# A change to a kernel

A Trainium2 kernel in Tile for eight cores. Each change is traced through the code before it is run; then its result is given, and at the end why.

## The inputs

From the reference program:

~~~python
D_MODEL = 1024
BATCH = 1
SEQ = 1024
DEPTH = 1
CHUNK = 64
HG_HEADS = 8
HG_DK = 64
HG_DV = 64
HG_WIDTH = HG_HEADS * HG_DK
CONV_WIDTH = 512
CONV_K = 3
N_BRANCH = 2
PEER_HEADS = 8
PEER_NKEYS = 128
PEER_N = PEER_NKEYS * PEER_NKEYS
PEER_QDIM = 256
PEER_HALF = PEER_QDIM // 2
PEER_TOPK = 16
PEER_BLOCK = 128
EPS = 1e-6
IN_SPLITS = [HG_WIDTH] * 4 + [CONV_WIDTH] * 3 + [N_BRANCH * D_MODEL]
IN_COLS = sum(IN_SPLITS)
kernel_name = "hybrid_hgrn2_shortconv_peer_block"
_drawn_inputs = setup_float32
def setup_float32(seed: int = 0) -> dict:
    key = jax.random.key(0)
    ks = jax.random.split(key, 18)
    f32 = jnp.float32
    nrm = lambda k, shape, scale: jax.random.normal(k, shape, f32) * scale
    gain = lambda k, shape: 1.0 + 0.02 * jax.random.normal(k, shape, f32)
    return {
        "x": jax.random.normal(ks[0], (BATCH, SEQ, D_MODEL), f32),
        "norm_mix_g": gain(ks[1], (DEPTH, D_MODEL)),
        "w_in": nrm(ks[2], (DEPTH, D_MODEL, IN_COLS), D_MODEL ** -0.5),
        "hg_lb_logits": nrm(ks[3], (DEPTH + 1, HG_WIDTH), 0.1),
        "hg_out_norm_g": gain(ks[4], (DEPTH, HG_WIDTH)),
        "conv_w": nrm(ks[5], (DEPTH, CONV_K, CONV_WIDTH), CONV_K ** -0.5),
        "w_branch_hg": nrm(ks[6], (DEPTH, HG_WIDTH, D_MODEL), HG_WIDTH ** -0.5),
        "w_branch_conv": nrm(ks[7], (DEPTH, CONV_WIDTH, D_MODEL), CONV_WIDTH ** -0.5),
        "w_out": nrm(ks[8], (DEPTH, D_MODEL, D_MODEL), D_MODEL ** -0.5),
        "norm_ffn_g": gain(ks[9], (DEPTH, D_MODEL)),
        "peer_w_query": nrm(ks[10], (DEPTH, D_MODEL, PEER_HEADS * PEER_QDIM), D_MODEL ** -0.5),
        "peer_keys1": nrm(ks[11], (DEPTH, PEER_HEADS, PEER_NKEYS, PEER_HALF), PEER_HALF ** -0.5),
        "peer_keys2": nrm(ks[12], (DEPTH, PEER_HEADS, PEER_NKEYS, PEER_HALF), PEER_HALF ** -0.5),
        "peer_u": nrm(ks[13], (DEPTH, PEER_N, D_MODEL), D_MODEL ** -0.5),
        "peer_v": nrm(ks[14], (DEPTH, PEER_N, D_MODEL), PEER_HEADS ** -0.5),
        "norm_final_g": gain(ks[15], (D_MODEL,)),
    }
def setup_float32(seed=0):
    import zlib
    import numpy as np
    out = dict(_drawn_inputs(seed))
    spreads = {}
    factors = {'hg_lb_logits': 4.449,
     'hg_out_norm_g': 11.979,
     'norm_final_g': 23.435,
     'norm_ffn_g': 10.985}
    for name, (base, spread) in spreads.items():
        noise = np.random.default_rng([zlib.crc32(name.encode()), seed]).standard_normal(out[name].shape)
        drawn = base * np.exp(spread * noise) if base else spread * noise
        out[name] = __import__('jax').numpy.asarray(drawn.astype(out[name].dtype))
    for name, factor in factors.items():
        out[name] = (out[name] * factor).astype(out[name].dtype)
    return out
def setup_inputs():
    return {k: jnp.asarray(v).astype(jnp.bfloat16) for k, v in setup_float32(0).items()}
~~~

## The kernel

This version passes the check below. Parts that the changes do not touch are left out, as marked.

~~~python
import contextlib
import numpy as np
import ml_dtypes
import concourse.bass as bass
from concourse import mybir
from concourse.kernels.custom_comms.mesh import (
    tile_mesh_allgather_device,
    tile_mesh_alltoall_device,
    tile_mesh_reducescatter_device,
)
F32 = mybir.dt.float32
F16 = mybir.dt.float16
BF = mybir.dt.bfloat16
# ... lines 14 to 19 left out
EPS = 1e-6
TG = 16
def input_shard_spec():
    return {
        "x": (None, ALL8, None),
        "peer_u": (None, ALL8, None),
        "peer_v": (None, ALL8, None),
        "conv_w": (None, None, ALL8),
        "hg_lb_logits": (None, ALL8),
        "hg_out_norm_g": (None, ALL8),
    }
def kernel(tc, ins, outs):
    nc = tc.nc
    out = outs[0]
# ... lines 34 to 46 stand in the diff
    code = np.concatenate([[a * 16 + b for b in range(na[a])] for a in range(16)]).astype(np.int32)
    c_code = nc.inline_tensor(np.tile(code[None], (128, 8)), name="c_code")
    c_blk = nc.inline_tensor(np.kron(np.eye(32), np.ones((4, 4))).astype(np.float32), name="c_blk")
    c_avg = nc.inline_tensor((np.kron(np.eye(2), np.ones((64, 64))) / 64).astype(ml_dtypes.bfloat16), name="c_avg")
    es = contextlib.ExitStack()
    with es:
        cst = es.enter_context(tc.sbuf_pool(name="cst", bufs=1))
        big = es.enter_context(tc.sbuf_pool(name="big", bufs=1))
        p1 = contextlib.ExitStack()
        w1 = p1.enter_context(tc.sbuf_pool(name="w1", bufs=1))
        hp = contextlib.ExitStack()
        H = hp.enter_context(tc.sbuf_pool(name="hg", bufs=1, side="right"))
        pps = contextlib.ExitStack()
        ps = pps.enter_context(tc.psum_pool(name="ps1", bufs=5))
        ptu_pool = pps.enter_context(tc.psum_pool(name="ptu1", bufs=2))
        pst = pps.enter_context(tc.psum_pool(name="pst1", bufs=1))
        win = ins["w_in"]
        x2 = big.tile([128, 1024], F32, name="x2")
        h2own = big.tile([128, 8, 128], F16, name="h2own")
        kT = big.tile([128, 16, 128], BF, name="kT")
        xo = w1.tile([128, 1024], BF, name="xo")
        nc.sync.dma_start(out=xo[:], in_=ins["x"][0, :, :])
        hto_inst = None
        def load_const(src, shape, dt, pool=cst, eng=None):
            t = pool.tile(shape, dt, name=src.name + "_sb")
            i_ = (eng or nc.sync).dma_start(out=t[:], in_=src[:, :])
            if hto_inst is not None:
                after(i_, hto_inst)
            return t
# ... lines 76 to 105 stand in the diff
        nc.scalar.activation(xn[:].bitcast(BF), xo[:], AF.Square, scale=1.0 / 32, accum_out=ss[:])
        dve_order = contextlib.ExitStack()
        dve_order.enter_context(tc.manual_schedule(engines={mybir.EngineType.DVE}))
        nc.scalar.activation(ss[:], ss[:], AF.Sqrt, bias=epsd[:])
# ... lines 110 to 124 stand in the diff
            for a in range(2):
                cc.wait_inc(cc.sems[a], 16, acquire=[hTs[a][:]])
        dve_order.close()
        nc.gpsimd.iota(iota4[:], [[0, 4], [1, 128]], base=0, channel_multiplier=0)
# ... lines 129 to 141 stand in the diff
        for a in range(2):
            i_ = nc.sync.dma_start(out=wgc[:, :, a * 128:(a + 1) * 128],
                                   in_=win[0, :, bass.ds(pid * 128 + (3584 + a * 1024), 128)].rearrange("(k p) n -> p k n", p=128))
            after(i_, hto_inst)
        for q in range(4):
            rs_ = slice(q * 2, q * 2 + 2)
            i_ = nc.sync.dma_start(out=wab[0:64, rs_, :], in_=ins["w_branch_hg"][0].rearrange("(r p) n -> p r n", p=64)[:, rs_, :])
# ... lines 149 to 199 stand in the diff
        nc.scalar.activation(lf[:], sg[:], AF.Ln, scale=lb[:, 2:3], bias=lb[:, 1:2])
        nc.vector.tensor_scalar(kk[:], sg[:], lb[:, 3:4], lb[:, 2:3], ALU.mult, ALU.add)
        nc.vector.tensor_tensor_scan(b[:], rst_sb[:], lf[:], 0.0, ALU.mult, ALU.add)
        b32 = b[:].rearrange("p (c t) -> p c t", t=32)
        b16 = b[:].rearrange("p (c t) -> p c t", t=16)
        eb = H.tile([128, 512], F32, name="eb")
        d1 = H.tile([128, 512], F32, name="d1", tag="T3")
        d2 = H.tile([128, 512], F32, name="d2", tag="T4")
        d3 = H.tile([128, 512], F32, name="d3", tag="T1")
        e3 = H.tile([128, 512], F32, name="e3", tag="T5")
# ... lines 210 to 217 stand in the diff
        for tt in range(8):
            for k in range(8):
                nc.tensor.matmul(pv[:, tt * 64:(tt + 1) * 64], hTk(k, tt), wc[:, k, 384:448], start=(k == 0), stop=(k == 7))
        nc.scalar.copy(v[:].rearrange("p a b -> p (a b)"), pv[:])
        for j in range(4):
            nc.gpsimd.tensor_copy(vm[32 * j:32 * j + 32, :, j, :], v[32 * j:32 * j + 32, :, :])
# ... lines 224 to 270 stand in the diff
            for h in range(2):
                for j in range(4):
                    nc.tensor.matmul(pu[h * 64:h * 64 + 64, :, 4 * j:4 * j + 4].rearrange("p e c -> p c e"), kdT[:, j, h, :],
# ... lines 274 to 285 stand in the diff
            n, a = i // 2, i % 2
            p = p if p is not None else ptu_pool.tile([128, 512], F32, name="p_g", tag="tu")
# ... lines 288 to 344 stand in the diff
        nc.tensor.matmul(pss[:], avg[:], osq[:], start=True, stop=True)
        gate1 = branch_gate(1, pg1, range(4, 8))
        nc.scalar.activation(ro[:], pss[:], AF.Ln, bias=epsb[:])
        nc.scalar.activation(ro[:], ro[:], AF.Exp, scale=-0.5)
        gate1()
        act_order.close()
        for h in range(2):
            hs = slice(h * 64, h * 64 + 64)
            nc.vector.tensor_mul(Y[0:64, h * 4:(h + 1) * 4, :].rearrange("p a b -> p (a b)"), mo[hs, :], ro[hs, :])
        branch_gate(2)()
        gs_last = branch_gate(3)()
        with tc.collective(replica_groups=GROUPS, shared_outs=[gR[:], Yr[:]], sems=2) as cc:
            cc.remote_dma_broadcast_einops(Yr[:], Y[:], remote_sem=cc.sems[0], rearrange="R p S f -> S p R f")
            cc.remote_dma_broadcast_einops(gR[:].rearrange("p r a t -> p r (a t)"), gS[:].rearrange("p r a t -> p r (a t)"),
# ... lines 359 to 378 stand in the diff
            after(i_, hto_inst)
        gff = w1.tile([128, 1024], BF, name="gff", tag="mg")
        after(nc.sync.dma_start(out=gff[:], in_=ins["norm_ffn_g"][0, :].partition_broadcast(128)), hto_inst)
        ksts = []
        for g in range(2):
            kst = w1.tile([128, 8, 128], BF, name="kst", bufs=2)
            after(nc.sync.dma_start(out=kst[:], in_=ins["peer_keys%d" % (g + 1)][0].rearrange("h n c -> n h c")), hto_inst)
            ksts.append(kst)
        hp.close()
        ma_first = None
        mgT = w1.tile([128, 8, 128], F16, name="mgT", tag="Y")
        for n in range(2):
            pa = ps.tile([128, 4, 128], F32, name="p_ma", tag="mm")
            pb = ps.tile([128, 4, 128], F32, name="p_mb", tag="mm")
            for j in range(4):
                cs = slice((n * 4 + j) * 128, (n * 4 + j + 1) * 128)
                for r in range(8):
                    mi_ = nc.tensor.matmul(pa[:, j, :], wab[0:64, r, cs], Yr[0:64, r, :], start=(r == 0), stop=(r == 7))
                    ma_first = ma_first or mi_
                    nc.tensor.matmul(pb[:, j, :], wab[64:128, r, cs], Yr[64:128, r, :], start=(r == 0), stop=(r == 7))
            t1 = w1.tile([128, 4, 128], F16, name="m1", bufs=2)
            t2 = w1.tile([128, 4, 128], F16, name="m2", bufs=2)
            nc.vector.scalar_tensor_tensor(t1[:], gR[:, n * 4:(n + 1) * 4, 0, :], 1.0, pa[:], ALU.add, ALU.mult)
            nc.vector.scalar_tensor_tensor(t2[:], gR[:, n * 4:(n + 1) * 4, 1, :], 1.0, pb[:], ALU.add, ALU.mult)
            nc.vector.tensor_add(mgT[:, n * 4:(n + 1) * 4, :], t1[:], t2[:])
        xss = cst.tile([128, 2], F32, name="xss")
# ... lines 405 to 411 stand in the diff
            for n in range(2):
# ... lines 413 to 419 stand in the diff
        with tc.manual_schedule(engines={ACT}):
            with tc.issue_after(gs_last.ins):
                nc.scalar.preload_act_table_set("sqrt_and_others")
            for n in range(2):
                sl = slice(n * 512, (n + 1) * 512)
                nc.vector.scalar_tensor_tensor(x2[:, sl], pxs[n][:], 0.5, xo[:, sl], ALU.mult, ALU.add)
                nc.scalar.activation(h2[:, sl].bitcast(BF), x2[:, sl], AF.Square, scale=1.0 / 32, accum_out=xss[:, n:n + 1])
            nc.vector.tensor_add(xss[:, 0:1], xss[:, 0:1], xss[:, 1:2])
            nc.scalar.activation(xss[:, 0:1], xss[:, 0:1], AF.Sqrt, bias=epsd[:])
        nc.vector.reciprocal(xss[:, 0:1], xss[:, 0:1])
        h2Ts = [big.tile([128, 8, 4, 128], F16, name="h2T%d" % a, tag="hT%d" % a) for a in range(2)]
        with tc.collective(replica_groups=GROUPS, shared_outs=[t[:] for t in h2Ts], sems=2) as cc:
            for n in range(2):
                sl = slice(n * 512, (n + 1) * 512)
# ... lines 434 to 440 stand in the diff
            for n in range(2):
                cc.wait_inc(cc.sems[n], 16, acquire=[h2Ts[n][:]])
        nrm.close()
        pe_order.close()
        wqs = es.enter_context(tc.sbuf_pool(name="wqs", bufs=1, side="right", reuse_waits="tile"))
        WV = wqs.tile([128, 8, 2048], BF, name="WV", tag="WV")
        for g in range(4):
            for a in range(2):
# ... lines 449 to 456 stand in the diff
        after(nc.sync.dma_start(out=gfin[:], in_=bass.AP(tensor=gfi.tensor, offset=gfi.offset, ap=[[0, 32], [256, 4], [1, 256]])), hto_inst)
        blk = load_const(c_blk, [128, 128], F32)
        p1.close()
        pps.close()
        w2 = es.enter_context(tc.sbuf_pool(name="w2", bufs=1, reuse_waits="tile"))
        ps2 = es.enter_context(tc.psum_pool(name="ps2", bufs=5, reuse_waits="tile"))
        act = w2.tile([128, 16, 8, 128], F16, name="act")
        us2 = []
        for a in range(2):
            t = w2.tile([128, 4, 1024], BF, name="us2", tag="OO", bufs=2)
            for i in range(4):
                after(nc.sync.dma_start(out=t[:, i, :], in_=ins["peer_u"][0, (8 + a * 4 + i) * 128:(9 + a * 4 + i) * 128, :]), h2_last)
            us2.append(t)
        qT = w2.tile([128, 16, 128], F16, name="qT", tag="qT")
        sp = w2.tile([128, 2048], I32, name="sp", tag="Gs", bufs=2)
        v12 = w2.tile([128, 16, 16], F32, name="v12")
        with tc.high_priority(offset=260):
            for g in range(5):
                if g < 4:
                    p = ps2.tile([128, 512], F32, name="p_q", tag="u")
# ... lines 477 to 480 left out
                    nc.scalar.copy(qT[:, g * 4:(g + 1) * 4, :], p[:].rearrange("p (a b) -> p a b", b=128))
                if g == 0:
                    continue
                p = ps2.tile([128, 512], F32, name="p_s", tag="u")
# ... lines 485 to 489 left out
            for m in range(16):
                sm = spf[:, m * 128:(m + 1) * 128]
                rep = w2.tile([128, 128], F32, name="rep", bufs=3)
# ... lines 493 to 495 left out
        for i in range(8, 16):
            turn_u(i)
        V = wqs.tile([128, 16, 1024], BF, name="V", tag="WV")
        for q in range(8):
            nc.sync.dma_start(out=V[:, q * 2:q * 2 + 2, :], in_=ins["peer_v"][0].rearrange("(i p) d -> p i d", p=128)[:, q * 2:q * 2 + 2, :])
# ... lines 501 to 504 left out
        iE = w2.tile([128, 16, 16, 16], F16, name="iE", tag="OO", bufs=2)
        nc.scalar.copy(iE[:], i12f[:].unsqueeze(3).to_broadcast([128, 16, 16, 16]))
        vv = v12[:].rearrange("p (h s) k -> p h s k", s=2)
        cand = w2.tile([128, 8, NCAND], F32, name="cand")
        for a in range(8):
            n = na[a]
            nc.vector.tensor_add(cand[:, :, int(offs[a]):int(offs[a]) + n], vv[:, :, 1, 0:n], vv[:, :, 0, a:a + 1].to_broadcast([128, 8, n]))
        nc.vector.tensor_add(cand[:, :, int(offs[8]):NCAND], vv[:, :, 0, 8:16], vv[:, :, 1, 0:1].to_broadcast([128, 8, 8]))
# ... lines 513 to 515 left out
        for h in range(8):
            rep2 = w2.tile([128, NCAND], F32, name="rep2", bufs=3)
# ... lines 518 to 526 left out
        eq = w2.tile([128, 16, 16, 16], F16, name="eq", tag="OO", bufs=2)
        nc.vector.tensor_tensor(eq[:], cf[:].unsqueeze(2).to_broadcast([128, 16, 16, 16]),
                                iotaA[:].rearrange("p (a k) -> p a k", k=16).unsqueeze(1).to_broadcast([128, 16, 16, 16]), ALU.is_equal)
        eqf = eq[:].rearrange("p m a k -> p (m a k)")
        nc.vector.tensor_mul(eqf, eqf, iE[:].rearrange("p m a k -> p (m a k)"))
        ge = w2.tile([128, 8, 16], F32, name="ge")
        nc.vector.tensor_sub(ge[:], ts[:], ts[:, :, 0:1].to_broadcast([128, 8, 16]))
        nc.scalar.activation(ge[:], ge[:], AF.Exp)
        for w in (8, 4, 2):
            nc.vector.tensor_add(eq[:, :, 0:w, :], eq[:, :, 0:w, :], eq[:, :, w:2 * w, :])
        trio = w2.tile([128, 3, 128], F16, name="trio")
        for s in range(2):
            eqs = eq[:].rearrange("p (h s) a k -> p h s a k", s=2)
            nc.vector.tensor_add(trio[:, s, :].rearrange("p (h k) -> p h k", k=16), eqs[:, :, s, 0, :], eqs[:, :, s, 1, :])
        gz = cst.tile([128, 8], F32, name="gz")
        nc.vector.tensor_reduce(gz[:], ge[:], AX.X, ALU.add)
        nc.vector.reciprocal(gz[:], gz[:])
# ... lines 544 to 550 stand in the diff
        iE3 = iotaE[:].rearrange("p (i t) -> p i t", t=TG)
        for pc in range(4):
            Gs = w2.tile([128, 128, 32], F16, name="Gs", tag="Gs", bufs=2)
            for tg in range(32 // TG):
                OO = w2.tile([128, 2, 128, TG], F16, name="OO", tag="OO", bufs=2)
                O1, O2 = OO[:, 0], OO[:, 1]
                t0 = pc * 32 + tg * TG
                bc = lambda s: trT[:, s, t0:t0 + TG].unsqueeze(1).to_broadcast([128, 128, TG])
                nc.vector.tensor_tensor(O1, iE3, bc(0), ALU.is_equal)
                nc.vector.tensor_tensor(O2, iE3, bc(1), ALU.is_equal)
                nc.vector.tensor_tensor(O2, O2, bc(2), ALU.mult)
                for t4 in range(TG // 4):
                    p = ps2.tile([128, 512], F32, name="p_G", tag="g", bufs=3)
                    for t in range(4):
                        nc.tensor.matmul(p[:, t * 128:(t + 1) * 128], O2[:, :, t4 * 4 + t], O1[:, :, t4 * 4 + t], start=True, stop=True)
                    o0 = tg * TG + t4 * 4
                    nc.scalar.copy(Gs[:, :, o0:o0 + 4], p[:].rearrange("p (t i) -> p i t", i=128))
            Gr = w2.tile([128, 8, 16, 32], F16, name="Gr", bufs=3)
            tile_mesh_alltoall_device(tc, Gr[:].rearrange("p r i t -> p r (i t)"),
                                      Gs[:].rearrange("p (s i) t -> p s (i t)", s=8), replica_groups=GROUPS)
            Grs.append(Gr)
        for q in range(2):
            for i in range(16):
                p = ps2.tile([128, 512], F32, name="p_u2", tag="u")
                for k in range(8):
                    nc.tensor.matmul(p[:], UTs[i // 8][:, k, (i % 8) * 128:(i % 8 + 1) * 128],
# ... lines 577 to 582 left out
        fr = w2.tile([128, 4, 256], BF, name="fr")
        fa = big.tile([128, 4, 8, 256], BF, name="fa", tag="UTa")
        fss = cst.tile([128, 4], F32, name="fss")
        out_v = out[0].rearrange("t d -> (t d)").rearrange("(r q e) -> q r e", r=8, e=256)
        Rgs = [w2.tile([128, 2, 8, 256], BF, name="Rg%d" % a, tag="OO", bufs=2) for a in range(2)]
        with tc.manual_schedule(engines={PE, POOL}), tc.collective(replica_groups=GROUPS, shared_outs=[t[:] for t in Rgs] + [fa[:]], sems=10) as cc:
            def finals(ci, g, r0, r1):
                rr = slice(r0, r1)
                pr = ps2.tile([128, 256], F32, name="p_r", tag="g", bufs=3)
                nc.tensor.matmul(pr[rr, :], idf32[rr, rr], x2r[rr, g, :], start=True, stop=False)
                for r in range(8):
                    nc.tensor.matmul(pr[rr, :], idb[rr, rr], Rgs[g // 2][rr, g % 2, r, :], start=False, stop=(r == 7))
                nc.scalar.activation(fr[rr, g, :], pr[rr, :], AF.Square, scale=1.0 / 32, accum_out=fss[rr, g:g + 1])
                yield
                pm = ps2.tile([128, 1], F32, name="p_m", tag="g", bufs=3)
# ... lines 598 to 600 left out
                nc.vector.scalar_tensor_tensor(fr[rr, g, :], pr[rr, :], fss[rr, g:g + 1], gfin[rr, :], ALU.mult, ALU.mult)
                cc.remote_dma_broadcast_einops(fa[rr, g, :, :], fr[rr, g, :], remote_sem=cc.sems[5 + ci], repeat="R p f -> S p R f")
                cc.wait_inc(cc.sems[5 + ci], 16, acquire=[fa[rr, g, :, :]])
                nc.sync.dma_start(out=out_v[g * 128 + r0:g * 128 + r1], in_=fa[rr, g, :, :])
                yield
            pending = None
            for vt in range(8):
# ... lines 608 to 612 left out
                Pp = w2.tile([128, 4, 256], BF, name="Pp", tag="Gs", bufs=2)
                for d in range(2):
                    pp = ps2.tile([128, 512], F32, name="p_v%d" % d, tag="u")
# ... lines 616 to 619 left out
                    (nc.vector.tensor_copy if d == 0 else nc.scalar.copy)(Pp[:, 2 * d:2 * d + 2, :].rearrange("p c e -> p (c e)"), pp[:])
                r0 = v2 * 64
                cc.remote_dma_broadcast_einops(Rgs[g // 2][r0:r0 + 64, g % 2, :, :], Pp[:], remote_sem=cc.sems[ci], rearrange="R (S t) c e -> S (t c) R e")
# ... lines 623 to 625 left out
                rr = slice(0, 128) if vt < 6 else slice(r0, r0 + 64)
# ... lines 627 to 629 left out
~~~

## The check

Each version is built for the chip and then run in the instruction-level simulator with its race detector on. The run must end, and the outputs must be finite and agree with the reference within bounds. A version can fail by a data race, a semaphore race, a deadlock, NaN or inf, wrong values, a read of memory that it has not written, or a refusal by the build. The simulator fills memory that was never written with NaN and refuses most reads of bytes that still belong to an earlier tile. Tile gives a tile its slot at its first write; tiles of one tag take their slots in the order in which the code first writes them, while other ready work may be reordered; a deadlock over slots is found when the kernel is built.

## Change 1, to the kernel above

~~~diff
--- before.py
+++ after.py
@@ -34,13 +34,10 @@
     pid = nc.partition_id()
     s_idx = np.arange(128)[:, None]
     t_idx = np.arange(128)[None, :]
-    same32 = (s_idx // 32) == (t_idx // 32)
-    m_cross = same32 & ((s_idx % 32) < 16) & ((t_idx % 32) >= 16)
     m_diag = ((s_idx // 16) == (t_idx // 16)) & (s_idx <= t_idx)
-    masks = np.concatenate([np.tile(m_cross, (1, 4)), np.tile(m_diag, (1, 4))], axis=1).astype(np.uint8)
-    c_masks = nc.inline_tensor(masks, name="c_masks")
-    c_idf = nc.inline_tensor(np.eye(128, dtype=np.float16), name="c_idf")
-    c_idb = nc.inline_tensor(np.eye(128).astype(ml_dtypes.bfloat16), name="c_idb")
+    c_masks = nc.inline_tensor(np.tile(m_diag, (1, 4)).astype(np.uint8), name="c_masks")
+    eye16 = np.concatenate([np.eye(128, dtype=np.float16).view(np.uint16), np.eye(128).astype(ml_dtypes.bfloat16).view(np.uint16)], axis=1)
+    c_id = nc.inline_tensor(eye16.view(np.float16), name="c_id")
     na = [16 // (a + 1) for a in range(16)]
     offs = np.concatenate([[0], np.cumsum(na)])
     NCAND = int(offs[-1])
@@ -76,30 +73,48 @@
         def after(inst, dep):
             tc.add_manual_dep(inst.ins, dep.ins.name, mybir.DependencyInfo(mybir.DependencyClass.Sync, mybir.DependencyReason.DATA),
                               reason="order")
+        rows = cst.tile([8, 128], BF, name="rows")
+        rowsb = cst.tile([6, 2, 64], BF, name="rowsb")
+        nc.scalar.dma_start(out=rows[:], in_=ins["norm_mix_g"][0, :].rearrange("(a p) -> a p", p=128))
+        idfb = load_const(c_id, [128, 256], F16, eng=nc.scalar)
+        idf, idb = idfb[:, 0:128], idfb[:, 128:256].bitcast(BF)
         nc.scalar.preload_act_table_set("sqrt_and_others")
-        rows = cst.tile([14, 128], BF, name="rows")
-        nc.vector.memset(rows[:], 0.0)
-        nc.scalar.dma_start(out=rows[0:8, :], in_=ins["norm_mix_g"][0, :].rearrange("(a p) -> a p", p=128))
-        idf = load_const(c_idf, [128, 128], F16, eng=nc.scalar)
-        idb = load_const(c_idb, [128, 128], BF)
-        nc.sync.dma_start(out=rows[8:10, 0:64], in_=ins["hg_lb_logits"][:, :])
-        nc.sync.dma_start(out=rows[10:11, 0:64], in_=ins["hg_out_norm_g"][:, :])
-        nc.sync.dma_start(out=rows[11:14, 64:128], in_=ins["conv_w"][0, :, :])
         wc = w1.tile([128, 8, 448], BF, name="wc")
-        def load_wc(j, o):
+        wofs = (512, 3072, 0, 2560, 1536, 2048, 1024)
+        def load_wc(j):
             return nc.sync.dma_start(
                 out=wc[:, :, j * 64:(j + 1) * 64],
-                in_=win[0, :, bass.ds(pid * 64 + o, 64)].rearrange("(k p) n -> p k n", p=128),
+                in_=win[0, :, bass.ds(pid * 64 + wofs[j], 64)].rearrange("(k p) n -> p k n", p=128),
             )
-        for j, o in ((0, 512), (1, 3072), (6, 1024)):
-            load_wc(j, o)
+        for j in (0, 2):
+            load_wc(j)
+        UTs = [big.tile([128, 8, 1024], BF, name="UT" + c, tag="UT" + c) for c in "ab"]
+        uss = {}
+        def load_u(i, dep=None):
+            uss[i] = w1.tile([128, 1024], BF, name="us", tag="us", bufs=8)
+            i_ = nc.sync.dma_start(out=uss[i][:], in_=ins["peer_u"][0, i * 128:(i + 1) * 128, :])
+            if dep is not None:
+                after(i_, dep)
+        def turn_u(i):
+            ptu = ptu_pool.tile([128, 8, 128], BF, name="ptu", tag="tu") if i < 8 else ps2.tile([128, 8, 128], BF, name="ptu", tag="g", bufs=3)
+            for k in range(8):
+                nc.tensor.transpose(ptu[:, k, :], (uss[i][:] if i < 8 else us2[i // 4 - 2][:, i % 4, :])[:, k * 128:(k + 1) * 128], idb)
+            for a in range(2):
+                (nc.vector.tensor_copy if a else nc.scalar.copy)(UTs[i // 8][:, a * 4:a * 4 + 4, (i % 8) * 128:(i % 8 + 1) * 128], ptu[:, a * 4:a * 4 + 4, :])
+        for i in range(3):
+            load_u(i)
+        for a in range(2):
+            nc.scalar.dma_start(out=rowsb[0:2, a, :], in_=ins["hg_lb_logits"][:, :])
+            nc.scalar.dma_start(out=rowsb[2:3, a, :], in_=ins["hg_out_norm_g"][:, :])
+            nc.scalar.dma_start(out=rowsb[3:6, a, :], in_=ins["conv_w"][0, :, :])
         iota4 = cst.tile([128, 512], I32, name="iota4")
         iotaA = cst.tile([128, 256], F16, name="iotaA")
         iotaE = cst.tile([128, 128 * TG], F16, name="iotaE")
-        cols = cst.tile([128, 14], F32, name="cols")
+        cols = cst.tile([128, 8], F32, name="cols")
+        colsb = cst.tile([128, 6], F32, name="colsb")
         ss = cst.tile([128, 1], F32, name="ss")
         idf32 = cst.tile([128, 128], F32, name="idf32")
-        nc.gpsimd.tensor_copy(idf32[:], idf[:])
+        nc.gpsimd.tensor_copy(idf32[:], idf)
         epsd = cst.tile([128, 1], F32, name="epsd")
         nc.vector.memset(epsd[:], EPS)
         xn = w1.tile([128, 1024], F16, name="xn", tag="mg")
@@ -110,15 +125,15 @@
         nc.vector.reciprocal(ss[:], ss[:])
         nc.vector.tensor_scalar(xn[:], xo[:], ss[:], None, ALU.mult)
         pt = ptu_pool.tile([128, 16], BF, name="pt_rows", tag="tu")
-        nc.tensor.transpose(pt[:, 0:14], rows[:], idb[0:14, 0:14])
-        nc.vector.tensor_copy(cols[:], pt[:, 0:14])
+        nc.tensor.transpose(pt[:, 0:8], rows[:], idb[0:8, 0:8])
+        nc.vector.tensor_copy(cols[:], pt[:, 0:8])
         hTs = [big.tile([128, 8, 4, 128], F16, name="hT%d" % a, tag="hT%d" % a) for a in range(2)]
         hTo = w1.tile([128, 8, 128], F16, name="hTo")
         with tc.collective(replica_groups=GROUPS, shared_outs=[t[:] for t in hTs], sems=2) as cc:
             for a in range(2):
                 pt = ptu_pool.tile([128, 4, 128], F16, name="pt_x", tag="tu")
                 for k in range(4):
-                    nc.tensor.transpose(pt[:, k, :], xn[:, (a * 4 + k) * 128:(a * 4 + k + 1) * 128], idf[:])
+                    nc.tensor.transpose(pt[:, k, :], xn[:, (a * 4 + k) * 128:(a * 4 + k + 1) * 128], idf)
                 hto_inst = nc.vector.tensor_mul(hTo[:, a * 4:a * 4 + 4, :], pt[:], cols[:, a * 4:a * 4 + 4].unsqueeze(2).to_broadcast([128, 4, 128]))
                 cc.remote_dma_broadcast_einops(hTs[a][:].rearrange("p r k t -> p r (k t)"), hTo[:, a * 4:a * 4 + 4, :].rearrange("p k t -> p (k t)"),
                                                remote_sem=cc.sems[a], repeat="R p f -> S p R f")
@@ -129,13 +144,13 @@
         nc.gpsimd.iota(iotaA[:], [[1, 16], [0, 16]], base=0, channel_multiplier=0, allow_small_or_imprecise_dtypes=True)
         nc.gpsimd.iota(iotaE[:], [[1, 128], [0, TG]], base=0, channel_multiplier=0, allow_small_or_imprecise_dtypes=True)
         hTk = lambda k, sl: hTs[k // 4][:, sl, k % 4, :]
-        for j, o in ((2, 0), (3, 2560), (4, 1536), (5, 2048)):
-            after(load_wc(j, o), hto_inst)
+        for j in (6, 1, 3, 4, 5):
+            after(load_wc(j), hto_inst)
         rst_sb = H.tile([128, 512], F32, name="rst")
         nc.gpsimd.memset(rst_sb[:], 1.0)
         nc.gpsimd.memset(rst_sb[:].rearrange("p (c t) -> p c t", t=32)[:, :, 0:1], 0.0)
         avg = load_const(c_avg, [128, 128], BF, H)
-        masks_sb = load_const(c_masks, [128, 1024], mybir.dt.uint8, H)
+        masks_sb = load_const(c_masks, [128, 512], mybir.dt.uint8, H)
         wab = w1.tile([128, 8, 1024], BF, name="wab")
         wo = w1.tile([128, 8, 1024], BF, name="wo")
         wgc = w1.tile([128, 8, 256], BF, name="wgc")
@@ -149,51 +164,62 @@
             after(i_, hto_inst)
             i_ = nc.sync.dma_start(out=wab[64:128, rs_, :], in_=ins["w_branch_conv"][0].rearrange("(r p) n -> p r n", p=64)[:, rs_, :])
             after(i_, hto_inst)
+        pt = ptu_pool.tile([128, 16], BF, name="pt_rowsb", tag="tu")
+        nc.tensor.transpose(pt[:, 0:6], rowsb[:].rearrange("p a b -> p (a b)"), idb[0:6, 0:6])
+        nc.vector.tensor_copy(colsb[:], pt[:, 0:6])
         lb = cst.tile([128, 4], F32, name="lb")
-        nc.vector.tensor_sub(lb[0:64, 0:1], cols[0:64, 8:9], cols[0:64, 9:10])
-        nc.scalar.activation(lb[0:64, 1:2], lb[0:64, 0:1], AF.Sigmoid)
-        nc.scalar.activation(lb[0:64, 2:3], lb[0:64, 0:1], AF.Sigmoid, scale=-1.0)
-        nc.vector.tensor_scalar(lb[0:64, 3:4], lb[0:64, 2:3], -1.0, None, ALU.mult)
-        nc.vector.tensor_copy(lb[64:128, :], lb[0:64, :])
+        nc.vector.tensor_sub(lb[:, 0:1], colsb[:, 0:1], colsb[:, 1:2])
+        nc.scalar.activation(lb[:, 1:2], lb[:, 0:1], AF.Sigmoid)
+        nc.scalar.activation(lb[:, 2:3], lb[:, 0:1], AF.Sigmoid, scale=-1.0)
+        nc.vector.tensor_scalar(lb[:, 3:4], lb[:, 2:3], -1.0, None, ALU.mult)
         gh = cst.tile([128, 1], F32, name="gh")
-        nc.vector.tensor_scalar(gh[0:64, :], cols[0:64, 10:11], 0.5, None, ALU.mult)
-        nc.vector.tensor_copy(gh[64:128, :], gh[0:64, :])
+        nc.vector.tensor_scalar(gh[:], colsb[:, 2:3], 0.5, None, ALU.mult)
         qs = H.tile([128, 512], F32, name="qs")
         sg = H.tile([128, 512], F32, name="sg", tag="T1")
         tq = H.tile([128, 512], F32, name="tq", tag="T2")
-        gc = H.tile([64, 1024], F32, name="gc")
-        chs = H.tile([128, 1024], F16, name="chs", tag="chs")
-        ccs = H.tile([128, 1024], F16, name="ccs")
-        u = H.tile([128, 1026], F16, name="u")
+        gc = H.tile([128, 512], F32, name="gc")
+        chs = H.tile([128, 512], F16, name="chs")
+        ccs = H.tile([128, 512], F16, name="ccs")
+        cbs = H.tile([128, 1024], F16, name="cbs")
+        u = H.tile([128, 514], F16, name="u")
         v = H.tile([128, 8, 64], F16, name="v")
         vm = H.tile([128, 8, 4, 64], F16, name="vm")
         PT = H.tile([128, 8, 128], F16, name="PT")
+        q1 = H.tile([128, 512], F16, name="q1")
+        k1 = H.tile([128, 512], F16, name="k1")
         Y = w1.tile([128, 8, 128], F16, name="Y", tag="Y")
         Yr = w1.tile([128, 8, 128], F16, name="Yr", tag="Yr")
         zer = cst.tile([128, 64], F16, name="zer")
         px = cst.tile([128, 17], F32, name="px")
         dw = cst.tile([128, 3, 64], F16, name="dw")
-        nc.gpsimd.memset(u[64:128, 0:2], 0.0)
+        dec = H.tile([128, 32, 16], F32, name="dec")
         nc.gpsimd.memset(vm[:], 0.0)
+        nc.gpsimd.memset(u[0:64, 0:2], 0.0)
         nc.gpsimd.memset(PT[:], 0.0)
+        nc.gpsimd.memset(k1[:], 0.0)
         epsb = cst.tile([128, 1], F32, name="epsb")
         nc.gpsimd.memset(epsb[:], EPS * 256.0)
         nc.gpsimd.memset(zer[:], 0.0)
         nc.gpsimd.memset(px[:, 0:1], 1.0)
-        for j in range(3):
-            nc.vector.tensor_scalar(dw[64:128, j, :], idf[64:128, 64:128], cols[64:128, 11 + j:12 + j], None, ALU.mult)
-        def proj(c0, n, p=None, ks=range(8)):
-            p = p or ps.tile([128, 512], F32, name="p_proj", tag="mm")
+        for n in range(2):
+            for j in range(3):
+                hs = slice(n * 64, n * 64 + 64)
+                nc.vector.tensor_scalar(dw[hs, j, :], idf[hs, hs], colsb[hs, 3 + j:4 + j], None, ALU.mult)
+        def proj(j, p=None, ks=range(8)):
+            p = p if p is not None else ps.tile([128, 512], F32, name="p_proj", tag="mm")
             for k in ks:
-                nc.tensor.matmul(p[:], wc[:, k, c0:c0 + 128], hTk(k, slice(n * 4, (n + 1) * 4)), start=(k == 0), stop=(k == 7))
+                for n in range(2):
+                    nc.tensor.matmul(p[n * 64:n * 64 + 64, :], wc[:, k, j * 64:(j + 1) * 64], hTk(k, slice(n * 4, (n + 1) * 4)), start=(k == 0), stop=(k == 7))
             return p
         PE, ACT, POOL = mybir.EngineType.PE, mybir.EngineType.Activation, mybir.EngineType.Pool
         pe_order = contextlib.ExitStack()
         pe_order.enter_context(tc.manual_schedule(engines={PE}))
-        pf = [proj(0, n, None, range(4)) for n in range(2)]
-        for n in range(2):
-            proj(0, n, pf[n], range(4, 8))
-            nc.scalar.activation(sg[n * 64:n * 64 + 64, :], pf[n][0:64, :], AF.Sigmoid)
+        for i in range(3):
+            turn_u(i)
+        pf = proj(0, None, range(4))
+        pq = proj(2, None, range(4))
+        proj(0, pf, range(4, 8))
+        nc.scalar.activation(sg[:], pf[:], AF.Sigmoid)
         lf = H.tile([128, 512], F32, name="lf", tag="T0")
         kk = H.tile([128, 512], F32, name="kk")
         b = H.tile([128, 512], F32, name="b")
@@ -210,8 +236,6 @@
         qe = H.tile([128, 512], F16, name="qe")
         qf = H.tile([128, 512], F16, name="qf")
         kd = H.tile([128, 512], F16, name="kd")
-        q1 = H.tile([128, 512], F16, name="q1")
-        k1 = H.tile([128, 512], F16, name="k1")
         q2 = H.tile([128, 512], F32, name="q2", tag="T0")
         k2 = H.tile([128, 512], F32, name="k2", tag="T2")
         pv = ps.tile([128, 512], F32, name="p_v", tag="mm")
@@ -224,47 +248,40 @@
         d1v = d1[:].rearrange("p (c t) -> p c t", t=32)
         nc.vector.tensor_sub(d1v, b32[:, :, 31:32].to_broadcast([128, 16, 32]), b32)
         nc.scalar.activation(d1[:], d1[:], AF.Exp)
-        d3v = d3[:].rearrange("p (c t) -> p c t", t=16)
-        nc.vector.tensor_sub(d3v, b16, b16[:, :, 7:8].to_broadcast([128, 32, 16]))
-        nc.vector.tensor_scalar(d3[:], d3[:], 80.0, -80.0, ALU.min, ALU.max)
-        nc.vector.tensor_mul(kd[:], kk[:], d1[:])
-        nc.scalar.activation(eb[:], b[:], AF.Exp)
-        nc.scalar.activation(e3[:], d3[:], AF.Exp)
-        nc.scalar.activation(d3[:], d3[:], AF.Exp, scale=-1.0)
-        for n in range(2):
-            r0 = n * 64
-            sl = slice(n * 512, (n + 1) * 512)
-            pq = proj(128, n)
-            nc.scalar.activation(tq[r0:r0 + 64, :], pq[0:64, :], AF.Tanh, scale=0.5)
-            nc.vector.scalar_tensor_tensor(qs[r0:r0 + 64, :], tq[r0:r0 + 64, :], 1.0, pq[0:64, :], ALU.add, ALU.mult)
-            nc.scalar.copy(ccs[64:128, sl], pq[64:128, :])
-            nc.scalar.copy(chs[64:128, sl], pf[n][64:128, :])
-        pgs = H.tile([128, 1024], F16, name="pgs")
-        def gate_proj(n):
-            sl = slice(n * 512, (n + 1) * 512)
-            pg = proj(256, n, ptu_pool.tile([128, 512], F32, name="p_pg", tag="tu"))
-            nc.scalar.copy(pgs[:, sl], pg[:])
-            nc.scalar.activation(gc[:, sl], pgs[0:64, sl], AF.Tanh, scale=0.5)
-        gate_proj(0)
-        kdT = H.tile([128, 4, 2, 64], F16, name="kdT")
-        ptk = pst.tile([128, 4, 128], F16, name="ptk", tag="tp")
-        for j in range(4):
-            nc.tensor.transpose(ptk[:, j, :], kd[:, j * 128:(j + 1) * 128], idf[:])
-        nc.vector.tensor_copy(kdT[:].rearrange("p a h d -> p a (h d)"), ptk[:])
-        dec = H.tile([128, 32, 16], F32, name="dec")
-        ebl = eb[:].rearrange("p (c t) -> p c t", t=32)[:, :, 31]
         d2v = d2[:].rearrange("p (c t) -> p c t", t=32)
         bm = b32[:, :, 15:16].to_broadcast([128, 16, 16])
         nc.gpsimd.tensor_sub(d2v[:, :, 0:16], bm, b32[:, :, 0:16])
         nc.gpsimd.tensor_sub(d2v[:, :, 16:32], b32[:, :, 16:32], bm)
-        nc.scalar.activation(d2[:], d2[:], AF.Exp)
+        d3v = d3[:].rearrange("p (c t) -> p c t", t=16)
+        nc.vector.tensor_sub(d3v, b16, b16[:, :, 7:8].to_broadcast([128, 32, 16]))
+        nc.vector.tensor_scalar(d3[:], d3[:], 80.0, -80.0, ALU.min, ALU.max)
+        nc.scalar.activation(eb[:], b[:], AF.Exp)
+        nc.vector.tensor_mul(kd[:], kk[:], d1[:])
+        proj(2, pq, range(4, 8))
+        nc.scalar.activation(tq[:], pq[:], AF.Tanh, scale=0.5)
+        nc.vector.scalar_tensor_tensor(qs[:], tq[:], 1.0, pq[:], ALU.add, ALU.mult)
+        nc.scalar.activation(e3[:], d3[:], AF.Exp)
+        nc.scalar.activation(d3[:], d3[:], AF.Exp, scale=-1.0)
+        ebl = eb[:].rearrange("p (c t) -> p c t", t=32)[:, :, 31]
         nc.gpsimd.tensor_copy(dec[:], ebl.unsqueeze(1).to_broadcast([128, 32, 16]))
         nc.gpsimd.memset(dec[:, :, 0:1], 0.0)
+        nc.scalar.activation(d2[:], d2[:], AF.Exp)
+        pch = proj(1)
+        nc.scalar.copy(chs[:], pch[:])
+        pcc = proj(3)
+        nc.scalar.copy(ccs[:], pcc[:])
+        kdT = H.tile([128, 4, 2, 64], F16, name="kdT")
+        ptk = pst.tile([128, 4, 128], F16, name="ptk", tag="tp")
+        for j in range(4):
+            nc.tensor.transpose(ptk[:, j, :], kd[:, j * 128:(j + 1) * 128], idf)
+        nc.vector.tensor_copy(kdT[:].rearrange("p a h d -> p a (h d)"), ptk[:])
         nc.vector.tensor_mul(q2[:], qs[:], e3[:])
         nc.vector.tensor_mul(k2[:], kk[:], d3[:])
-        nc.gpsimd.tensor_mul(k1[:], kk[:], d2[:])
-        nc.gpsimd.tensor_mul(q1[:], qs[:], d2[:])
-        gate_proj(1)
+        half = lambda t, o: t[:].rearrange("p (c t) -> p c t", t=32)[:, :, o:o + 16]
+        nc.gpsimd.tensor_mul(half(k1, 0), half(kk, 0), half(d2, 0))
+        nc.gpsimd.tensor_mul(half(q1, 16), half(qs, 16), half(d2, 16))
+        pg = proj(4, ptu_pool.tile([128, 512], F32, name="p_pg", tag="tu"))
+        nc.scalar.activation(gc[:], pg[:], AF.Tanh, scale=0.5)
         S16 = H.tile([128, 64, 16], F16, name="S16")
         for eh in range(2):
             pu = ps.tile([128, 32, 16], F32, name="p_u", tag="mm")
@@ -274,12 +291,35 @@
                                      vm[:, h * 4 + j, :, eh * 32:(eh + 1) * 32], start=True, stop=True)
             nc.vector.tensor_tensor_scan(S16[:, eh * 32:(eh + 1) * 32, :].rearrange("p e c -> p (e c)"), dec[:].rearrange("p e c -> p (e c)"),
                                          pu[:].rearrange("p e c -> p (e c)"), 0.0, ALU.mult, ALU.add)
+        nc.gpsimd.tensor_mul(u[:, 2:514], chs[:], ccs[:])
+        nc.gpsimd.tensor_copy(u[64:128, 0:2], u[0:64, 512:514])
+        pa = ps.tile([128, 8, 64], F32, name="p_s1", tag="mm")
+        for j in range(4):
+            for h in range(2):
+                hb = h * 64
+                sl = slice(j * 128, (j + 1) * 128)
+                nc.tensor.matmul(pa[:, h * 4 + j, :].rearrange("p (c t) -> p c t", t=16), k1[hb:hb + 64, sl],
+                                 q1[hb:hb + 64, sl].rearrange("p (c t) -> p c t", t=32)[:, :, 16:32], start=True, stop=True)
+        for c in range(4):
+            rs_ = slice(c * 32, c * 32 + 16)
+            nc.scalar.copy(PT[rs_, :, c * 32 + 16:c * 32 + 32], pa[rs_, :, c * 16:(c + 1) * 16])
+        pbs = []
+        for h in range(2):
+            hb = h * 64
+            pb = ps.tile([128, 512], F32, name="p_s2", tag="mm")
+            for j in range(4):
+                sl = slice(j * 128, (j + 1) * 128)
+                nc.tensor.matmul(pb[:, sl], k2[hb:hb + 64, sl], q2[hb:hb + 64, sl], start=True, stop=True)
+            pbs.append(pb)
         nc.vector.tensor_mul(qe[:], qs[:], eb[:])
         nc.vector.tensor_tensor_scan(px[:, 1:17], ebl, zer[:, 0:16], 1.0, ALU.mult, ALU.add)
         Se = H.tile([128, 64], F16, name="Se")
         nc.vector.tensor_copy(Se[64:128, :], S16[0:64, :, 15])
         nc.vector.tensor_mul(qf[64:128, :].rearrange("p (c t) -> p c t", t=32), qe[64:128, :].rearrange("p (c t) -> p c t", t=32),
                              px[64:128, 0:16].unsqueeze(2).to_broadcast([64, 16, 32]))
+        for h in range(2):
+            nc.vector.copy_predicated(PT[:, h * 4:(h + 1) * 4, :].rearrange("p a b -> p (a b)"), masks_sb[:], pbs[h][:])
+        nc.vector.scalar_tensor_tensor(gc[:], gc[:], 1.0, pg[:], ALU.add, ALU.mult)
         gS = w1.tile([128, 8, 2, 128], F16, name="gS")
         gR = w1.tile([128, 8, 2, 128], F16, name="gR")
         def branch_gate(i, p=None, ks=range(8)):
@@ -288,57 +328,39 @@
             for k in ks:
                 nc.tensor.matmul(p[:], wgc[:, k, a * 128:(a + 1) * 128], hTk(k, slice(n * 4, (n + 1) * 4)), start=(k == 0), stop=(k == 7))
             return lambda: nc.scalar.activation(gS[:, n * 4:(n + 1) * 4, a, :], p[:].rearrange("p (s t) -> p s t", t=128), AF.Tanh, scale=0.5)
-        branch_gate(0)()
-        for h in range(2):
-            hb = h * 64
-            pb = ps.tile([128, 512], F32, name="p_s2", tag="mm")
-            for j in range(4):
-                sl = slice(j * 128, (j + 1) * 128)
-                nc.tensor.matmul(pb[:, sl], k2[hb:hb + 64, sl], q2[hb:hb + 64, sl], start=True, stop=True)
-            pa = ps.tile([128, 512], F32, name="p_s1", tag="mm")
-            for j in range(4):
-                sl = slice(j * 128, (j + 1) * 128)
-                nc.tensor.matmul(pa[:, sl], k1[hb:hb + 64, sl], q1[hb:hb + 64, sl], start=True, stop=True)
-            PTh = PT[:, h * 4:(h + 1) * 4, :].rearrange("p a b -> p (a b)")
-            nc.vector.copy_predicated(PTh, masks_sb[:, 512:1024], pb[:])
-            nc.vector.copy_predicated(PTh, masks_sb[:, 0:512], pa[:])
-        cv = H.tile([128, 1024], F16, name="cv", tag="chs")
+        pcb = proj(5, ptu_pool.tile([128, 512], F32, name="p_cb", tag="tu"))
+        cv = H.tile([128, 1024], F16, name="cv")
         for n in range(2):
             sl = slice(n * 512, (n + 1) * 512)
-            nc.gpsimd.tensor_mul(u[64:128, 2 + n * 512:2 + (n + 1) * 512], chs[64:128, sl], ccs[64:128, sl])
-            nc.vector.scalar_tensor_tensor(gc[:, sl], gc[:, sl], 1.0, pgs[0:64, sl], ALU.add, ALU.mult)
-        for n in range(2):
-            sl = slice(n * 512, (n + 1) * 512)
-            pc_ = ptu_pool.tile([128, 512], F32, name="p_cv", tag="tu")
+            hs = slice(n * 64, n * 64 + 64)
+            nc.scalar.copy(cbs[64:128, sl], pcb[hs, :])
+            pc_ = ps.tile([128, 512], F32, name="p_cv", tag="mm")
             for d in range(3):
-                nc.tensor.matmul(pc_[64:128, :], dw[64:128, d, :], u[64:128, d + n * 512:d + (n + 1) * 512], start=(d == 0), stop=(d == 2))
-            nc.scalar.copy(cv[64:128, sl], pc_[64:128, :])
-            nc.gpsimd.tensor_mul(Y[64:128, n * 4:(n + 1) * 4, :].rearrange("p a b -> p (a b)"), cv[64:128, sl], pgs[64:128, sl])
+                nc.tensor.matmul(pc_[64:128, :], dw[hs, d, :], u[hs, d:d + 512], start=(d == 0), stop=(d == 2))
+            cv_last = nc.scalar.copy(cv[64:128, sl], pc_[64:128, :])
+            nc.gpsimd.tensor_mul(Y[64:128, n * 4:(n + 1) * 4, :].rearrange("p a b -> p (a b)"), cv[64:128, sl], cbs[64:128, sl])
         osq = H.tile([128, 512], BF, name="osq", tag="T4")
         mo = H.tile([128, 512], F32, name="mo", tag="T3")
         ro = H.tile([128, 512], F32, name="ro", tag="T5")
-        pos = []
+        po = ps.tile([128, 512], F32, name="p_o", tag="mm")
         for h in range(2):
-            hb = h * 64
-            po = ps.tile([128, 512], F32, name="p_o", tag="mm")
-            pos.append(po)
-            oh = po[hb:hb + 64, :]
-            nc.tensor.matmul(oh, Se[64:128, :] if h else zer[0:64, :], qf[64:128, :] if h else qe[0:64, :], start=True, stop=False, skip_group_check=True)
-            for c in range(1, 16):
+            nc.tensor.matmul(po[h * 64:h * 64 + 64, :], Se[64:128, :] if h else zer[0:64, :], qf[64:128, :] if h else qe[0:64, :], start=True, stop=False, skip_group_check=True)
+        for c in range(1, 16):
+            for h in range(2):
+                hb = h * 64
                 cl = slice(c * 32, (c + 1) * 32)
-                nc.tensor.matmul(oh[:, cl], S16[hb:hb + 64, :, c - 1], qe[hb:hb + 64, cl], start=False, stop=False, skip_group_check=True)
-        for h in range(2):
-            hb = h * 64
-            for j in range(4):
-                nc.tensor.matmul(pos[h][hb:hb + 64, j * 128:(j + 1) * 128], v[:, h * 4 + j, :], PT[:, h * 4 + j, :], start=False, stop=True, skip_group_check=True)
+                nc.tensor.matmul(po[hb:hb + 64, cl], S16[hb:hb + 64, :, c - 1], qe[hb:hb + 64, cl], start=False, stop=False, skip_group_check=True)
+        for j in range(4):
+            for h in range(2):
+                hb = h * 64
+                nc.tensor.matmul(po[hb:hb + 64, j * 128:(j + 1) * 128], v[:, h * 4 + j, :], PT[:, h * 4 + j, :], start=False, stop=True, skip_group_check=True)
+        with tc.issue_after(cv_last.ins):
+            nc.scalar.preload_act_table_set("natural_log_exp_and_others")
         act_order = contextlib.ExitStack()
         act_order.enter_context(tc.manual_schedule(engines={ACT}))
-        for h in range(2):
-            hs = slice(h * 64, h * 64 + 64)
-            nc.scalar.activation(osq[hs, :], pos[h][hs, :], AF.Square)
-            if h == 0:
-                nc.scalar.preload_act_table_set("natural_log_exp_and_others")
-            nc.vector.scalar_tensor_tensor(mo[hs, :], pos[h][hs, :], gh[hs, :], gc[:, h * 512:(h + 1) * 512], ALU.mult, ALU.mult)
+        nc.scalar.activation(osq[:], po[:], AF.Square)
+        nc.vector.scalar_tensor_tensor(mo[:], po[:], gh[:], gc[:], ALU.mult, ALU.mult)
+        branch_gate(0)()
         pg1 = ptu_pool.tile([128, 512], F32, name="p_g", tag="tu")
         branch_gate(1, pg1, range(4))
         pss = ps.tile([128, 512], F32, name="p_ss", tag="mm")
@@ -359,20 +381,8 @@
                                            remote_sem=cc.sems[1], rearrange="R p S f -> S p R f")
             cc.wait_inc(cc.sems[0], 16, acquire=[Yr[:]])
             cc.wait_inc(cc.sems[1], 16, acquire=[gR[:]])
-        UTs = [big.tile([128, 8, 1024], BF, name="UT" + c, tag="UT" + c) for c in "ab"]
-        uss = {}
-        def load_u(i):
-            uss[i] = w1.tile([128, 1024], BF, name="us", tag="us", bufs=8)
-            i_ = nc.sync.dma_start(out=uss[i][:], in_=ins["peer_u"][0, i * 128:(i + 1) * 128, :])
-            after(i_, hto_inst)
-        def turn_u(i):
-            ptu = ptu_pool.tile([128, 8, 128], BF, name="ptu", tag="tu") if i < 8 else ps2.tile([128, 8, 128], BF, name="ptu", tag="g", bufs=3)
-            for k in range(8):
-                nc.tensor.transpose(ptu[:, k, :], (uss[i] if i < 8 else us2[i // 4 - 2][:, i % 4, :])[:, k * 128:(k + 1) * 128], idb[:])
-            for a in range(2):
-                (nc.vector.tensor_copy if a else nc.scalar.copy)(UTs[i // 8][:, a * 4:a * 4 + 4, (i % 8) * 128:(i % 8 + 1) * 128], ptu[:, a * 4:a * 4 + 4, :])
-        for i in range(8):
-            load_u(i)
+        for i in range(3, 8):
+            load_u(i, hto_inst)
         for q in range(4):
             rs_ = slice(q * 2, q * 2 + 2)
             i_ = nc.sync.dma_start(out=wo[:, rs_, :], in_=ins["w_out"][0].rearrange("(k p) n -> p k n", p=128)[:, rs_, :])
@@ -405,7 +415,7 @@
         for g in range(2):
             ptk2 = ptu_pool.tile([128, 8, 128], BF, name="ptk2", tag="tu")
             for k in range(8):
-                nc.tensor.transpose(ptk2[:, k, :], ksts[g][:, k, :], idb[:])
+                nc.tensor.transpose(ptk2[:, k, :], ksts[g][:, k, :], idb)
             nc.scalar.copy(kT[:, g * 8:(g + 1) * 8, :], ptk2[:])
         pxs = [ps.tile([128, 512], F32, name="p_x%d" % n, tag="mm") for n in range(2)]
         for a in range(2):
@@ -413,7 +423,7 @@
                 for k in range(a * 4, a * 4 + 4):
                     nc.tensor.matmul(pxs[n][:], mgT[:, k, :], wo[:, k, n * 512:(n + 1) * 512], start=(k == 0), stop=(k == 7))
         h2 = w1.tile([128, 1024], F16, name="h2", tag="Yr")
-        for i in range(4):
+        for i in range(3, 8):
             turn_u(i)
         nrm = contextlib.ExitStack()
         nrm.enter_context(tc.high_priority(offset=60))
@@ -434,7 +444,7 @@
                 nc.vector.scalar_tensor_tensor(h2[:, sl], x2[:, sl], xss[:, 0:1], gff[:, sl], ALU.mult, ALU.mult)
                 pth = pst.tile([128, 4, 128], F16, name="pth", tag="tp")
                 for k in range(4):
-                    pth_last = nc.tensor.transpose(pth[:, k, :], h2[:, n * 512 + k * 128:n * 512 + (k + 1) * 128], idf[:])
+                    pth_last = nc.tensor.transpose(pth[:, k, :], h2[:, n * 512 + k * 128:n * 512 + (k + 1) * 128], idf)
                 h2_last = nc.scalar.copy(h2own[:, n * 4:(n + 1) * 4, :], pth[:])
                 cc.remote_dma_broadcast_einops(h2Ts[n][:].rearrange("p r k t -> p r (k t)"), h2own[:, n * 4:(n + 1) * 4, :].rearrange("p k t -> p (k t)"),
                                                remote_sem=cc.sems[n], repeat="R p f -> S p R f")
@@ -449,8 +459,6 @@
                 i_ = nc.sync.dma_start(out=WV[:, a * 4:a * 4 + 4, g * 512:(g + 1) * 512],
                                        in_=ins["peer_w_query"][0].rearrange("(k p) n -> p k n", p=128)[:, a * 4:a * 4 + 4, g * 512:(g + 1) * 512])
                 after(i_, ma_first)
-        for i in range(4, 8):
-            turn_u(i)
         gfin = cst.tile([128, 256], BF, name="gfin")
         gfi = ins["norm_final_g"][:]
         codes = load_const(c_code, [128, 8 * NCAND], I32)
@@ -544,7 +552,7 @@
         nc.vector.tensor_mul(trio[:, 2, :].rearrange("p (h k) -> p h k", k=16), ge[:], gz[:].unsqueeze(2).to_broadcast([128, 8, 16]))
         ptr = ps2.tile([128, 3, 128], F16, name="ptr", tag="g", bufs=3)
         for s in range(3):
-            nc.tensor.transpose(ptr[:, s, :], trio[:, s, :], idf[:])
+            nc.tensor.transpose(ptr[:, s, :], trio[:, s, :], idf)
         trT = w2.tile([128, 3, 128], F16, name="trT")
         nc.vector.tensor_copy(trT[:], ptr[:])
         Grs = []
~~~

### Trace

1. The diff, hunk by hunk.
- Constants: the mask becomes `[128,512]` with m_diag only, and one f16 tensor `c_id` `[128,256]` holds both identities.
- Rows: `rows` becomes `[8,128]`, `rowsb` `[6,2,64]` is new, and `idf`/`idb` become slices of `idfb`. UTs and `load_u`/`turn_u` move up, with three early loads.
- Transposes use `idb[0:8,0:8]` and `idf`. The loads of `wc` are reordered.
- `lb`, `gh` and `dw` take 128 partitions from `colsb`. `gc`, `chs`, `ccs` and `u` are halved and `cbs` is new. `proj(j)` writes two 64-partition halves of one bank.
- The chain is reordered: `k1`/`q1` only on half chunks, and `pgs` is gone.
- The score products change to one `pa` `[128,8,64]` for both values of h, two `pbs`, and ACT copies into PT.
- Convolution by halves, one `po` for both values of h, `branch_gate(0)` later.
- `turn_u(3..7)` comes before the second norm.

2. Is every byte of `rows` and `rowsb` written before its transpose? `norm_mix_g` has 1024 values, so `"(a p) -> a p", p=128` fills 8x128. For a=0 and a=1, rows 0:2, 2:3 and 3:6 of `rowsb` are loaded, so all six rows by 128 columns are filled and the removed memset is not needed. The transpose gives `colsb` partition a*64+b, both halves equal, which replaces the old copies of `lb` and `gh`.

3. The identity. The columns 128:256 of `idfb` hold bf16 bits and are read through `.bitcast(BF)`. Both types take two bytes, and 256 bytes of offset is aligned. `idf` and `idb` are now access patterns, and every printed use drops `[:]` or slices directly. `turn_u` takes `uss[i][:]`. This is consistent.

4. `wc`. `wofs` is (512, 3072, 0, 2560, 1536, 2048, 1024). Loads take j = 0, 2, then 6, 1, 3, 4, 5, so all seven blocks arrive. `proj(0)`, `(2)`, `(1)`, `(3)`, `(4)`, `(5)` match the old columns f, q, ch, cc, g, cb; v still reads 384:448, which is j=6.

5. Does `proj` break accumulation? At k=0, n=0 has start for partitions 0:64, then n=1 has start for 64:128, and k=1 follows for both. The Trainium skill's PSUM page gives the cleared region as the bank times the quadrants written, so the second start clears quadrants 2 and 3 only. Both matmuls contract over K=128, one row tile, so they differ in column tile only. The sum stands.

6. Slots of tag "mm" (5): pf, pq, pv, pch, pcc take five, and the later tiles take slots as they are freed. pf is released by the sigmoid, pq by the `qs` instruction, pv by the copy into `v`, pch and pcc by the two copies, the pu banks by the S16 scans, pa by the PT copies and pb0 by `copy_predicated`. Each release depends only on matmuls earlier in the PE order. Tag "tu" (2): rows, two x tiles, rowsb, three ptu, pg, pcb, gate 0. Before gate 0 and pg1 the two slots are held by pg, whose last reader is the `gc` product, and pcb, read by the `cbs` copies. No cycle appears.

7. `u`. Columns 0:2 of partitions 0:64 are memset, columns 2:514 are chs*ccs, and partitions 64:128 take `u[0:64, 512:514]`, times 510 and 511. The Pool copy reads other cores' partitions, which needs a wait; Tile's dependency tracking of `u` supplies it. Taps `u[hs, d:d+512]` stay within 514 for d=0 and d=2.

8. `q1` and `k1` halves. `k1` is memset, then `half(k1, 0)` is written. `q1` is written only at 16:32 of each 32, and the matmul reads only `[:, :, 16:32]`. No unwritten byte is read. PT rows c*32..c*32+15 take `pa` columns c*16..c*16+15, so c=0 fills PT columns 16:32 and c=3 fills 112:128. These are the old m_cross cells, and m_diag covers the others. The values are right if `pa` is right.

9. How is `pa` written? The loop is `for j in range(4)`, `for h in range(2)`, with lhsT `k1[hb:hb + 64, sl]`. Trip j=0,h=0 contracts partitions 0:64, row tile 0, into columns 0:64 of all 128 output partitions. The next instruction, j=0,h=1, contracts 64:128, row tile 64, into columns 256:320 of the same partitions. The tile is 8*64*4 = 2048 bytes, exactly one bank. Trip j=3 repeats this with columns 192:256 and 448:512. All eight matmuls alternate row tiles into one bank and the same four quadrants, 64 fp32 columns each.

10. Does anything keep those neighbours apart? Both are on PE with no instruction of another engine between, so no wait separates them. The PE manual schedule fixes issue order only. The Trainium skill's TensorE page says matmuls in different row groups run concurrently, starting about 4 ns apart. Its PSUM page says different row tiles may not access one bank at the same time, that software must synchronize them, and that such writes into one bank and quadrant collide at four or more columns. Tile gives two TensorE instructions queue order alone, expressly not enough across row tiles. The old code allocated a separate `p_s1` inside the loop over h, so the two values of h had different banks; the `pbs` loop still does so.

11. Does `po` share the fault? Head 0 uses rows 0:64 and partitions 0:64; head 1 uses rows 64:128 and partitions 64:128. The bank is shared but the quadrants differ, and measured collisions are per bank and quadrant. It is weaker than `pa`. Its start bits also split by quadrant, so each value of h accumulates correctly. `pc_` takes one row tile per bank.

12. Space and operands. In the right-hand pool gc falls 2 KiB, pgs 2, ccs 1, u 1 and the masks 0.5, while cbs adds 2 and chs plus cv add 1, so use falls. `gc` with `pg`, and `mo` with `po`, have one PSUM input each.

13. Weighing: dataflow, indices, slots and initial values close. The unordered pair of row tiles on the bank of `pa` does not. It sits in the fixed PE order, so it does not depend on the schedule; the remaining doubt is whether the simulator's detector models row-tile concurrency. The forecast is a PSUM bank conflict between the h=0 and h=1 matmuls into `pa`.

Verdict before the run: it fails with a data race (chance of passing: 36 in 100).

### Result

The version failed with a data race.

~~~text
concourse.bass_interp.WorkerRaceCondition: Worker process crashed during simulation: 1 (exit code 1), 2 (exit code 1), 3 (exit code 1), 4 (exit code 1), 5 (exit code 1), 6 (exit code 1), 7 (exit code 1), 8 (exit code 1)
Worker 1 raised bass_rust.PsumBankConflict: PSUM bank conflict (core 0): PE WRITE(p_s1_523) and the earlier PE WRITE(p_s1_523) both use PSUM bank 4, partitions 0-31, and nothing orders them: the earlier instruction is PE instruction #398 and engine PE is only synchronized with PE instructions through #332. PSUM collision: two Tensor Engine matmuls from different row tiles (stationary operands at SBUF partitions 0 and 64, tiling mode 64x128) write the same PSUM bank quadrant (partitions 0-127 and 0-127) without ordering. The PE array runs different row tiles of one tiling mode concurrently; on  [cut]
Prior Instruction I-524 :  PE Matmult wait:S[Pool_88]>=23 out=[dt.float32@p_s1_523_set:[[512, 128], [1, 64]]] in=[dt.float16@q1_242_set+16:[[512, 64], [32, 4], [1, 16]], dt.float16@k1_243_set:[[512, 64], [1, 128]]] start_tensor_calc=True stop_tensor_calc=True tile_size=(64, 128) tile_position=(0, 0) ldweights=False  layer=timed_kernel
Current Instruction I-525 :  PE Matmult out=[dt.float32@p_s1_523_set+256:[[512, 128], [1, 64]]] in=[dt.float16@q1_242_set+32784:[[512, 64], [32, 4], [1, 16]], dt.float16@k1_243_set+32768:[[512, 64], [1, 128]]] start_tensor_calc=True stop_tensor_calc=True tile_size=(64, 128) tile_position=(64, 0) ldweights=False  layer=timed_kernel
Prior Instruction Traceback:
File "kernel.py", line 301, in kernel
nc.tensor.matmul(pa[:, h * 4 + j, :].rearrange("p (c t) -> p c t", t=16), k1[hb:hb + 64, sl],
~~~

## Trying a fix

Steps 9 and 10 found this fault: I-524 and I-525 are trip j=0 for h=0 and h=1, row tiles 0 and 64, both in p_s1's bank 4. A repair must give each head its own bank, since TensorE order cannot separate row tiles.

~~~diff
--- before.py
+++ after.py
@@ -294,14 +294,15 @@
         nc.gpsimd.tensor_mul(u[:, 2:514], chs[:], ccs[:])
         nc.gpsimd.tensor_copy(u[64:128, 0:2], u[0:64, 512:514])
-        pa = ps.tile([128, 8, 64], F32, name="p_s1", tag="mm")
+        pas = [ps.tile([128, 4, 64], F32, name="p_s1", tag="mm") for h in range(2)]
         for j in range(4):
             for h in range(2):
                 hb = h * 64
                 sl = slice(j * 128, (j + 1) * 128)
-                nc.tensor.matmul(pa[:, h * 4 + j, :].rearrange("p (c t) -> p c t", t=16), k1[hb:hb + 64, sl],
+                nc.tensor.matmul(pas[h][:, j, :].rearrange("p (c t) -> p c t", t=16), k1[hb:hb + 64, sl],
                                  q1[hb:hb + 64, sl].rearrange("p (c t) -> p c t", t=32)[:, :, 16:32], start=True, stop=True)
         for c in range(4):
             rs_ = slice(c * 32, c * 32 + 16)
-            nc.scalar.copy(PT[rs_, :, c * 32 + 16:c * 32 + 32], pa[rs_, :, c * 16:(c + 1) * 16])
+            for h in range(2):
+                nc.scalar.copy(PT[rs_, h * 4:(h + 1) * 4, c * 32 + 16:c * 32 + 32], pas[h][rs_, :, c * 16:(c + 1) * 16])
         pbs = []
         for h in range(2):
~~~

Two live tiles never share a bank, so the two values of h no longer meet. One more "mm" tile takes one more freed slot, and each release needs only earlier matmuls, so no deadlock is expected. The eight copies cover the same PT cells. A hidden fault in the shared po bank remains possible, but its two values of h write different quadrants. Passing is likely. Chance of passing: 86 in 100.

The patched version passed the check.

The run confirms that separate banks for the two values of h end the conflict and that nothing else fails this check; it was not run on a chip. The patch cures the fault and keeps the narrow `k1`/`q1` products. It gives up one more bank of the five of tag "mm" at that point, and the PT copies become eight instead of four. The bank of `po`, which both values of h also share, was left as it was. The try says that a repair must give each head its own bank; that is too strict. Queue order alone cannot separate the row tiles, but a wait on the completion of the matmuls of one h before those of the other would also order them.

## Why change 1 failed

Different row tiles must not access one PSUM bank at the same time, and software has to order them. This is the rule of the Trainium skill's PSUM page, and the message applies it to each bank quadrant. Before the change, `p_s1` was allocated inside the loop over h, so each value of h (called a head above, in fact a 64-partition half) wrote its own bank. A chip would be harmed: the page records error 1004 for such writes at four or more columns, and these have 64.

The trace in hindsight. The forecast was right. Steps 9 and 10 decided it. Two sentences beside the cause are false. Step 11 says that head 0 of `po` uses rows 0:64 and head 1 rows 64:128; that holds for the `Se`/`zer` and `S16` matmuls, but the last eight take `v[:, h * 4 + j, :]` and `PT[:, h * 4 + j, :]` and contract over all 128 partitions. Their outputs stay in the quadrants of their own h, so that step's conclusion stands. Step 7 says that the Pool copy into `u[64:128, 0:2]` reads other cores' partitions; the Q7 cores are counted from the start partition of the operand, so the cores that read `u[0:64, 512:514]` are the ones that wrote it. Its conclusion about `u` stands too. The doubt in step 13, whether the detector models row-tile concurrency, is settled by the message: it does. The weaker case in step 11, `po`, where the two values of h share a bank but use different quadrants, stands unchanged in the patched version, so the check accepts it; that pass settles nothing about a chip.

To carry over. When a change merges separate PSUM tiles into one, compare the start partitions of the stationary operands, and the tiling modes, of the matmuls into it that no wait or explicit drain separates, neighbours or not: if they fall in different row tiles of one tiling mode and write the same bank and quadrants, disjoint columns and PE program order do not protect them.
